# A change to a kernel

A Trainium2 kernel in Tile for eight cores. Each change is traced through the code before it is run; then its result is given, and at the end why.

## The inputs

From the reference program:

~~~python
D_MODEL = 1024
BATCH = 1
SEQ = 1024
DEPTH = 2
HEAD_DIM = 64
A_HEADS = 4
A_QK = 2 * HEAD_DIM
A_V = 2 * HEAD_DIM
A_WIDTH = A_HEADS * A_V
B_HEADS = 8
B_DIM = HEAD_DIM
B_WIDTH = B_HEADS * B_DIM
DILATED_BRANCHES = ((128, 1), (512, 4), (2048, 16))
ATTN_BLOCK = 128
EVEN_IN = 2 * A_HEADS * A_QK + A_WIDTH + 3 * B_WIDTH
C_HEADS = 4
C_DK = D_MODEL // 2 // C_HEADS
C_DV = D_MODEL // C_HEADS
C_GATE_RANK = 16
C_TAU = 16.0
C_CHUNK = 64
ODD_IN = 2 * C_HEADS * C_DK + 2 * C_HEADS * C_DV + C_GATE_RANK
FFN_HIDDEN = -(-8 * D_MODEL // (3 * 256)) * 256
N_EVEN = (DEPTH + 1) // 2
N_ODD = DEPTH // 2
EPS = 1e-6
kernel_name = "hybrid_diffattn_dilated_gla_block"
f32 = jnp.float32
_drawn_inputs = setup_float32
def setup_float32(seed: int = 0) -> dict:
    key = jax.random.key(0)
    ks = jax.random.split(key, 20)
    def w(k, shape, fan_in, gain=1.0):
        return jax.random.normal(k, shape, f32) * (gain * fan_in ** -0.5)
    return {
        "x": jax.random.normal(ks[0], (BATCH, SEQ, D_MODEL), f32),
        "c": jax.random.normal(ks[1], (BATCH, D_MODEL), f32),
        "ada_w": w(ks[2], (DEPTH, D_MODEL, 6 * D_MODEL), D_MODEL, 0.5),
        "ada_b": 0.01 * jax.random.normal(ks[3], (DEPTH, 6 * D_MODEL), f32),
        "norm_g": 1.0 + 0.02 * jax.random.normal(ks[4], (DEPTH, 4, D_MODEL), f32),
        "ev_w_in": w(ks[5], (N_EVEN, D_MODEL, EVEN_IN), D_MODEL),
        "ev_lambda": 0.1 * jax.random.normal(ks[6], (N_EVEN, 4, HEAD_DIM), f32),
        "ev_subln_g": 1.0 + 0.02 * jax.random.normal(ks[7], (N_EVEN, A_V), f32),
        "ev_w_out": w(ks[8], (N_EVEN, A_WIDTH + B_WIDTH, D_MODEL), A_WIDTH + B_WIDTH),
        "od_w_in": w(ks[9], (N_ODD, D_MODEL, ODD_IN), D_MODEL),
        "od_w_g2": w(ks[10], (N_ODD, C_GATE_RANK, C_HEADS * C_DK), C_GATE_RANK),
        "od_b_g2": 0.1 * jax.random.normal(ks[11], (N_ODD, C_HEADS * C_DK), f32),
        "od_head_g": 1.0 + 0.02 * jax.random.normal(ks[12], (N_ODD, C_DV), f32),
        "od_w_out": w(ks[13], (N_ODD, C_HEADS * C_DV, D_MODEL), C_HEADS * C_DV),
        "ffn_w_gate": w(ks[14], (DEPTH, D_MODEL, FFN_HIDDEN), D_MODEL),
        "ffn_w_up": w(ks[15], (DEPTH, D_MODEL, FFN_HIDDEN), D_MODEL),
        "ffn_w_down": w(ks[16], (DEPTH, FFN_HIDDEN, D_MODEL), FFN_HIDDEN),
    }
def setup_float32(seed=0):
    import zlib
    import numpy as np
    out = dict(_drawn_inputs(seed))
    spreads = {}
    factors = {}
    for name, (base, spread) in spreads.items():
        noise = np.random.default_rng([zlib.crc32(name.encode()), seed]).standard_normal(out[name].shape)
        drawn = base * np.exp(spread * noise) if base else spread * noise
        out[name] = __import__('jax').numpy.asarray(drawn.astype(out[name].dtype))
    for name, factor in factors.items():
        out[name] = (out[name] * factor).astype(out[name].dtype)
    return out
def setup_inputs():
    return {k: jnp.asarray(v).astype(jnp.bfloat16) for k, v in setup_float32(0).items()}
~~~

## The kernel

This version passes the check below. Parts that the changes do not touch are left out, as marked.

~~~python
import functools
import math
import numpy as np
from concourse import bass, mybir
from concourse.libnrt import (
    TRN2_NUM_CORES_PER_NODE,
    PhysicalAddress,
    get_dma_mask_from_physical,
    logical_to_physical_core_id,
)
from concourse.kernels.custom_comms.operand import DstId, remote_transfer
NODE = TRN2_NUM_CORES_PER_NODE
BF = mybir.dt.bfloat16
F32 = mybir.dt.float32
ACT = mybir.ActivationFunctionType
ALU = mybir.AluOpType
AX = mybir.AxisListType
GR = [list(range(8))]
EPS = 1e-6
D = 1024
HID = 1408
MT = HID // 128
NEG = -1.0e30
EXP_SET = "natural_log_exp_and_others"
SILU_SET = "silu_and_others"
LAM_INIT = 0.8 - 0.6 * math.exp(0.0)
def input_shard_spec():
    return {
        "ffn_w_gate": (None, None, "hbm"),
        "ffn_w_up": (None, None, "hbm"),
        "ffn_w_down": (None, "hbm", None),
        "od_w_out": (None, "hbm", None),
        "od_w_g2": (None, None, "hbm"),
        "od_b_g2": (None, "hbm"),
    }
@functools.cache
def phys_of(par):
    return [logical_to_physical_core_id(lg, par, trn_type="TRN2") for lg in range(NODE)]
def arms(tc):
    n = NODE if phys_of(0) == phys_of(1) else 4 * NODE
    for arm in tc.SwitchCoreId([mybir.EngineType.Pool], n=n):
        ph = phys_of(arm.node_id_4 & 1)
        lg = arm.logical % NODE
        base = lg - lg % 8
        yield lg % 8, ph[lg], [ph[base + i] for i in range(8)]
# ... lines 46 to 48 left out
    for pd, dst, src in sorted(items, key=lambda it: bin(get_dma_mask_from_physical(ps, it[0])).count("1")):
# ... lines 50 to 58 left out
def exchange(tc, shared, plan_of, total, per):
    with tc.collective(replica_groups=GR, shared_outs=shared, sems=1, alternate_barrier_sems=True) as cc:
        for r, ps, ph in arms(tc):
            items = [(ph[q], dst, src) for q, dst, src in plan_of(r)]
            cc.remote_dma_fused(sends(cc.sems[0].sem, ps, items, per))
        cc.wait_inc(cc.sems[0], total, acquire=shared)
def bcast(tc, dst, src, **kw):
    with tc.collective(replica_groups=GR, shared_outs=[dst], sems=1) as cc:
        inc = cc.remote_dma_broadcast_einops(dst, src, remote_sem=cc.sems[0], **kw)
        cc.wait_inc(cc.sems[0], inc, acquire=[dst])
# ... lines 69 to 74 left out
    core = np.zeros((8, 8), np.float32)
    for r in range(8):
        core[r, 0] = -(2.0 ** (-2.0 * (r // 2 + 1)))
        core[r, 1] = -(2.0 ** (-1.0 * (r + 1)))
        for q in range(3):
            core[r, 2 + q] = 1.0 if q < r // 2 else 0.0
        core[r, 5] = r % 2
        core[r, 6] = 1 - r % 2
# ... lines 83 to 95 left out
def kernel(tc, ins, outs):
    nc = tc.nc
    out = outs[0]
    x_in = ins["x"][0]
    V, S, G, T = nc.vector, nc.scalar, nc.gpsimd, nc.tensor
    mb_np, core_np, u_np, m_np = const_arrays()
    mb_d = nc.inline_tensor(mb_np, name="mb_tab")
    core_d = nc.inline_tensor(core_np, name="core_tab")
    u_d = nc.inline_tensor(u_np, name="u_tab")
    m_d = nc.inline_tensor(m_np, name="m_tab")
    id_d = nc.inline_tensor(np.eye(128, dtype=np.float32), name="id_tab")
    pid = nc.partition_id()
    par = pid % 2
    from contextlib import ExitStack
    with ExitStack() as es:
        pp = es.enter_context(tc.sbuf_pool(name="persist", bufs=1))
        ps = es.enter_context(tc.psum_pool(name="psum", bufs=1))
        def PA(name, dt=F32):
            return ps.tile([128, 1024], F32, name=name, tag="A", bufs=2)
        def PB(name, shape=(128, 512), dt=F32):
            return ps.tile(list(shape), dt, name=name, tag="B", bufs=4)
        def load(dst, src, eng=None):
            return (eng or nc.sync).dma_start(out=dst, in_=src)
        ident_f = pp.tile([128, 128], F32, name="ident_f")
        ident = pp.tile([128, 128], BF, name="ident")
        tri = pp.tile([128, 128], F32, name="tri")
        U4 = pp.tile([128, 512], BF, name="U4")
        core = pp.tile([128, 8], F32, name="core")
        cols = pp.tile([128, 72], F32, name="cols")
        mods = pp.tile([128, 2, 48], F32, name="mods")
        wg0 = pp.tile([128, 8, HID], BF, name="wg", tag="wg")
        wu0 = pp.tile([128, 8, HID], BF, name="wu", tag="wu")
        wd0 = pp.tile([128, MT, D], BF, name="wd", tag="wd")
        x_f = pp.tile([128, D], F32, name="x_f")
        x_b = pp.tile([128, D], BF, name="x_b")
        t_row = pp.tile([128, D], F32, name="t_row")
        A_row = [pp.tile([128, D], BF, name=f"A_row{i}") for i in range(2)]
        junk = pp.tile([128, D], BF, name="junk")
        diag = pp.tile([128, 128], BF, name="diag")
        hT_own = pp.tile([128, 8, 128], BF, name="hT_own")
        one1 = pp.tile([1, 1], BF, name="one1")
        epst = pp.tile([128, 1], F32, name="epst")
        def preload(which):
            tc.keep_in_program_order(S.preload_act_table_set(which))
# ... lines 140 to 142 left out
        def gate(dst, dep):
            V.tensor_copy(dst[0:1], dep[0:1])
        def rstd2(ssq, name):
            b_ = pp.tile([128, 1], F32, name=name + "b", tag="rs_b", bufs=2)
            r = pp.tile([128, 1], F32, name=name, tag="rs_r", bufs=2)
            S.activation(b_[:], ssq[:, 1:2], ACT.Identity, scale=1.0 / D, bias=epst[:, 0:1])
            S.activation(r[:], ssq[:, 0:1], ACT.Ln, scale=1.0 / D, bias=b_[:, 0:1])
            S.activation(r[:], r[:], ACT.Exp, scale=-0.5)
            return r
# ... lines 152 to 164 left out
        def post_norm(yh, arow, name, stats=True):
            ssq = pp.tile([128, 2], F32, name=name + "ssq", tag="ssq2", bufs=2)
            hs = [slice(0, 512), slice(512, 1024)]
            for h in range(2):
                S.activation(junk[:, hs[h]], yh[h][:], ACT.Square, accum_out=ssq[:, h:h + 1])
            for h in (1, 0):
                V.tensor_tensor(t_row[:, hs[h]], yh[h][:], arow[:, hs[h]], ALU.mult)
            r = rstd2(ssq, name + "r")
            ssx = pp.tile([128, 2], F32, name=name + "ssx", tag="ssx", bufs=2)
            for h in range(2):
                V.scalar_tensor_tensor(x_b[:, hs[h]], t_row[:, hs[h]], r[:, 0:1], x_f[:, hs[h]], ALU.mult, ALU.add)
                if stats:
                    S.activation(junk[:, hs[h]], x_b[:, hs[h]], ACT.Square, accum_out=ssx[:, h:h + 1])
            state["r"] = r
            return ssx
        def x_update():
            V.scalar_tensor_tensor(x_f[:], t_row[:], state["r"][:, 0:1], x_f[:], ALU.mult, ALU.add)
        def row_bcast(dst, colv, name):
            cb = pp.tile([128, 8], BF, name=name + "cb", tag="cb", bufs=2)
            V.tensor_copy(cb[:], colv)
            for hf in range(2):
                p = PB(f"{name}{hf}", (128, 4, 128))
                for c in range(4):
                    T.matmul(p[:, c, :], cb[:, hf * 4 + c:hf * 4 + c + 1].to_broadcast([128, 128]), ident[:], start=True, stop=True)
                (V.tensor_copy if hf else S.copy)(dst[:, hf * 512:(hf + 1) * 512], p[:].rearrange("p c t -> p (c t)"))
        def ffn(layer, g, u, d, arow, sp, ssx, last, after=None):
            gcol = sp.tile([128, 8], F32, name=f"gcol{layer}")
            h_par = sp.tile([128, 8, 128], BF, name=f"hpar{layer}")
# ... lines 193 to 201 left out
            for hi, h in enumerate((hT_own, h_par)):
                act = sp.tile([128, MT, 128], BF, name=f"act{layer}{hi}")
                acts.append(act)
                for m0 in range(0, MT, 4):
# ... lines 206 to 213 left out
                    sg = sp.tile([128, 512], F32, name=f"sg{layer}{hi}{m0}", tag="sg", bufs=2)
# ... lines 215 to 217 left out
            dsend = sp.tile([128, D], BF, name=f"dsend{layer}")
            drecv = sp.tile([128, D], BF, name=f"drecv{layer}")
# ... lines 220 to 234 left out
        q1 = p1.enter_context(tc.sbuf_pool(name="ph1", bufs=1))
        cT = q1.tile([128, 8], BF, name="cT")
        load(cT[:], ins["c"][0].rearrange("(p j) -> p j", j=8))
        xb = q1.tile([128, 8, D], BF, name="xb", tag="xb")
        def load_x(t):
            load(xb[:, t:t + 1], x_in[t * 128:(t + 1) * 128].rearrange("(b p) d -> p b d", p=128))
        load_x(0)
        load_x(1)
        ada_a = q1.tile([128, 8, 256], BF, name="ada_a")
        load(ada_a[:], ins["ada_w"][0].rearrange("(p j) n -> p j n", j=8)[:, :, bass.ds(pid * 256, 256)])
        adab = q1.tile([1, 1536], BF, name="adab")
        load(adab[:, 0:256], ins["ada_b"][0:1, bass.ds(pid * 256, 256)])
        load(x_b[:], x_in[bass.ds(pid * 128, 128), :])
        load(ident_f[:], id_d[:, :])
        load_x(2)
        load(core[:], core_d[bass.ds(pid, 1), :].to_broadcast([128, 8]))
        wq = q1.tile([128, 8, 449], BF, name="wq")
        V.memset(wq[:, :, 384:385], 0.0)
        win = ins["ev_w_in"][0].rearrange("(c p) n -> p c n", p=128)
        hd2 = (pid // 2) * 128
        def load_wq(o, base, wd_):
            load(wq[:, :, o:o + wd_], win[:, :, bass.ds(base, wd_)])
        load_wq(0, 0 + pid * 64, 64)
        load_wq(64, 1536 + pid * 64, 64)
        load_wq(128, 512 + pid * 64, 64)
        load_wq(192, 2048 + pid * 64, 64)
        rows = q1.tile([72, 128], F32, name="rows")
        rows_b = q1.tile([72, 128], BF, name="rows_b")
        V.memset(rows_b[:], 0.0)
        TB = q1.tile([128, 1024], F32, name="TB")
        TA = q1.tile([128, 1024], F32, name="TA")
        lamr = q1.tile([128, 4, 64], BF, name="lamr")
        U4f = q1.tile([128, 512], F32, name="U4f", tag="sn", bufs=3)
        lp = q1.tile([128, 2, 64], F32, name="lp")
        ls = q1.tile([128, 2], F32, name="ls")
        nlam = q1.tile([128, 1], F32, name="nlam")
        G.iota(TA[:], pattern=[[-1, 1024]], base=896, channel_multiplier=1, allow_small_or_imprecise_dtypes=True)
        V.tensor_copy(ident[:], ident_f[:])
        ce = q1.tile([128, 8], F32, name="ce")
        cs = q1.tile([128, 8], BF, name="cs")
        S.activation(ce[:], cT[:], ACT.Exp, scale=-1.0)
        V.tensor_scalar(ce[:], ce[:], 1.0, None, ALU.add)
        V.reciprocal(ce[:], ce[:])
        V.tensor_tensor(cs[:], ce[:], cT[:], ALU.mult)
        def mod_cols(pm, i0, a, b0, n):
            for m in range(n):
                for j in range(8):
                    T.matmul(pm[:, i0 + m:i0 + m + 1], a[:, j, m * 128:(m + 1) * 128], cs[:, j:j + 1], start=j == 0, stop=False)
                T.matmul(pm[:, i0 + m:i0 + m + 1], adab[0:1, b0 + m * 128:b0 + (m + 1) * 128], one1[:], start=False, stop=True)
        pm0 = PB("pm0")
        mod_cols(pm0, 0, ada_a, 0, 2)
        mr0 = q1.tile([128, 8, 3], F32, name="mr0")
        ms0 = q1.tile([128, 3], F32, name="ms0")
        S.activation(junk[:], x_b[:], ACT.Square, accum_out=ms0[:, 2:3])
        V.tensor_copy(ms0[:, 0:2], pm0[:, 0:2])
        bcast(tc, mr0[:], ms0[:], repeat="R p f -> S p R f")
        for t in range(3, 8):
            gate(xb[:, t, 0:1], ms0[:, 0:1])
            load_x(t)
        load(rows_b[0:64, :], ins["norm_g"].rearrange("l i (c p) -> (l i c) p", p=128))
        load(rows_b[64:65, :], ins["ev_subln_g"][:, :])
        load(rows_b[65:67, :], ins["od_head_g"][0].rearrange("(c p) -> c p", p=128))
        load_wq(256, 1024 + hd2, 128)
        load_wq(385, 2560 + pid * 64, 64)
        load(TB[:], mb_d[:, :])
        load(lamr[:], ins["ev_lambda"][:, :, :].to_broadcast([128, 4, 64]))
        load(adab[:, 256:768], ins["ada_b"][0:1, bass.ds(2048 + pid * 512, 512)])
        load(adab[:, 768:1536], ins["ada_b"][1:2, bass.ds(pid * 768, 768)])
        load(tri[:], m_d[:, :])
        load(U4f[:], u_d[:, :])
        V.tensor_copy(mods[:, 0, 0:16].rearrange("p (r f) -> p r f", r=8), mr0[:, :, 0:2])
        tbx = q1.tile([128, 1024], F32, name="tbx", tag="sn", bufs=3)
        G.tensor_scalar(tbx[:], TA[:], core[:, 1:2], None, ALU.mult)
        G.tensor_scalar(TA[:], TA[:], core[:, 0:1], None, ALU.mult)
        G.affine_select(out=TA[:], in_=TA[:], pattern=[[-1, 1024]], compare_op=ALU.is_ge, fill=NEG, base=896, channel_multiplier=1)
        G.tensor_tensor(TB[:], TB[:], tbx[:], ALU.add)
        ssq8 = q1.tile([128, 8], F32, name="ssq8")
        lr8 = q1.tile([128, 8], F32, name="lr8")
        r8 = q1.tile([128, 8], F32, name="r8")
        h1T = q1.tile([128, 8, 1024], BF, name="h1T")
        for t in range(8):
            if t < 3:
                jv = q1.tile([128, D], BF, name=f"jv{t}", tag="p", bufs=3)
                if t == 1:
                    S.activation(jv[:], xb[:, t, :], ACT.Square, accum_out=ssq8[:, t:t + 1])
                else:
                    V.tensor_tensor_reduce(jv[:], xb[:, t, :], xb[:, t, :], 1.0, 0.0, ALU.mult, ALU.add, ssq8[:, t:t + 1])
                S.activation(lr8[:, t:t + 1], ssq8[:, t:t + 1], ACT.Ln, scale=1.0 / D, bias=epst[:, 0:1])
                S.activation(r8[:, t:t + 1], lr8[:, t:t + 1], ACT.Exp, scale=-0.5)
            elif t == 3:
                S.activation(lr8[:, 3:8], mr0[:, 3:8, 2], ACT.Ln, scale=1.0 / D, bias=epst[:, 0:1])
                S.activation(r8[:, 3:8], lr8[:, 3:8], ACT.Exp, scale=-0.5)
            dg = q1.tile([128, 128], BF, name=f"dg{t}", tag="dg", bufs=3)
            V.tensor_scalar(dg[:], ident[:], r8[:, t:t + 1], None, ALU.mult)
            for hf in range(2):
                p = PB(f"h1p{t}{hf}", (128, 4, 128))
                for c in range(4):
                    T.matmul(p[:, c, :], xb[:, t, (hf * 4 + c) * 128:(hf * 4 + c + 1) * 128], dg[:], start=True, stop=True)
                if hf:
                    V.tensor_copy(h1T[:, 4:8, t * 128:(t + 1) * 128], p[:])
                else:
                    S.copy(h1T[:, 0:4, t * 128:(t + 1) * 128], p[:])
        V.tensor_copy(rows[:], rows_b[:])
        pr = PB("prows")
        T.transpose(pr[:, 0:72], rows[:], ident_f[0:72, 0:72])
        V.tensor_copy(cols[:], pr[:, 0:72])
        a1 = q1.tile([128, 8], F32, name="a1")
        shb = q1.tile([128, 8], BF, name="shb")
        V.scalar_tensor_tensor(a1[:], mods[:, 0, 8:16], 1.0, cols[:, 0:8], ALU.add, ALU.mult)
        V.tensor_copy(shb[:], mods[:, 0, 0:8])
        qkb = q1.tile([128, 2], F32, name="qkb")
        vb = q1.tile([128, 193], F32, name="vb")
        pb1 = PB("pb1")
        for i in range(2):
            for k in range(8):
                T.matmul(pb1[:, i:i + 1], wq[:, k, i * 128:(i + 1) * 128], shb[:, k:k + 1], start=k == 0, stop=k == 7)
        V.tensor_scalar(qkb[:, 0:1], pb1[:, 0:1], 0.125, None, ALU.mult)
        V.tensor_copy(qkb[:, 1:2], pb1[:, 1:2])
        for k in range(8):
            V.tensor_scalar(wq[:, k, 0:256], wq[:, k, 0:256], a1[:, k:k + 1], None, ALU.mult)
        qT = q1.tile([128, 1024], BF, name="qT")
        kT = q1.tile([128, 1024], BF, name="kT")
        vs = q1.tile([128, 8, 193], BF, name="vs")
        def proj_qk0(n):
            for i, (dst, o, sc) in enumerate(((qT, 0, 0.125), (kT, 128, 1.0))):
                p = PB(f"qk{o}{n}")
                for k in range(8):
                    T.matmul(p[:], wq[:, k, o:o + 128], h1T[:, k, n * 512:(n + 1) * 512], start=k == 0, stop=k == 7)
                S.activation(dst[:, n * 512:(n + 1) * 512], p[:], ACT.Identity, bias=qkb[:, i:i + 1], scale=sc)
        def v_prep():
            pb2 = PB("pb2")
            for k in range(8):
                T.matmul(pb2[:, 0:193], shb[:, k:k + 1].to_broadcast([128, 128]), wq[:, k, 256:449], start=k == 0, stop=k == 7)
            V.tensor_copy(vb[:], pb2[:, 0:193])
            V.memset(vb[:, 128:129], 1.0)
            for k in range(8):
                V.tensor_scalar(wq[:, k, 256:449], wq[:, k, 256:449], a1[:, k:k + 1], None, ALU.mult)
        def proj_v0(t):
            p = PB(f"vp{t}", (128, 2, 193))
            for i in range(2):
                for k in range(8):
                    T.matmul(p[:, i, :], h1T[:, k, (t + i) * 128:(t + i + 1) * 128], wq[:, k, 256:449], start=k == 0, stop=k == 7)
            V.tensor_tensor(vs[:, t:t + 2, :], p[:], vb[:].unsqueeze(1).to_broadcast([128, 2, 193]), ALU.add)
        V.tensor_copy(U4[:], U4f[:])
        wo0 = q1.tile([128, 8, D], BF, name="wo0")
        ada_r = q1.tile([128, 8, 1280], BF, name="ada_r", tag="xb")
        load(ada_r[:, :, 0:512], ins["ada_w"][0].rearrange("(p j) n -> p j n", j=8)[:, :, bass.ds(2048 + pid * 512, 512)])
        load(ada_r[:, :, 512:1280], ins["ada_w"][1].rearrange("(p j) n -> p j n", j=8)[:, :, bass.ds(pid * 768, 768)])
        gate(wo0[:, 0, 0:1], shb[:, 0:1])
        load(wo0[:], ins["ev_w_out"][0].rearrange("(c p) n -> p c n", p=128))
        for a in range(0, 8, 2):
            gate(wg0[:, a, 0:1], shb[:, 0:1])
            load(wg0[:, a:a + 2], ins["ffn_w_gate"][0, a * 128:(a + 2) * 128].rearrange("(c p) n -> p c n", p=128))
        for a in range(0, 8, 2):
            gate(wu0[:, a, 0:1], shb[:, 0:1])
            load(wu0[:, a:a + 2], ins["ffn_w_up"][0, a * 128:(a + 2) * 128].rearrange("(c p) n -> p c n", p=128))
        o_send = q1.tile([128, 8, 192], BF, name="o_send")
        o_recv = q1.tile([128, 8, 192], BF, name="o_recv")
        items = [(qb, hd) for qb in range(7, -1, -1) for hd in range(2)]
        heads = ((0, TA, 0, 128, 128, 0), (64, TB, 128, 64, 0, 128))
        live = {}
        def att_scores(i):
            qb, hd = items[i]
            hb, tab = heads[hd][:2]
            nk = (qb + 1) * 128
            sp_ = PA(f"s{qb}{hb}")
            for n0 in range(0, nk, 512):
                n1 = min(n0 + 512, nk)
                T.matmul(sp_[:, n0:n1], qT[hb:hb + 64, qb * 128:(qb + 1) * 128], kT[hb:hb + 64, n0:n1], start=True, stop=True)
            sn = t_row if i % 5 == 3 else x_f if i % 5 == 4 else q1.tile([128, 1024], F32, name=f"sn{qb}{hb}", tag="sn", bufs=3)
            nm = q1.tile([128, 1], F32, name=f"nm{qb}{hb}", tag="nm", bufs=4)
            V.tensor_tensor_reduce(sn[:, :nk], sp_[:, :nk], tab[:, 896 - qb * 128:1024], -1.0, 3.0e38, ALU.add, ALU.min, nm[:])
            pr_ = junk if i % 4 == 3 else q1.tile([128, 1024], BF, name=f"p{qb}{hb}", tag="p", bufs=3)
            S.activation(pr_[:, :nk], sn[:, :nk], ACT.Exp, bias=nm[:], scale=-1.0)
            live[i] = pr_
        def att_flip(i):
            qb, hd = items[i]
            pr_ = live[i]
            ptp = PB(f"ptp{qb}{hd}", (128, 8, 128), BF)
            for b in range(qb + 1):
                T.transpose(ptp[:, b, :], pr_[:, b * 128:(b + 1) * 128], ident[:])
            pt = q1.tile([128, 8, 128], BF, name=f"pt{qb}{hd}", tag="pt", bufs=3)
            if hd and qb % 2:
                V.tensor_copy(pt[:, :qb + 1, :], ptp[:, :qb + 1, :])
            else:
                S.copy(pt[:, :qb + 1, :], ptp[:, :qb + 1, :])
            live[i] = pt
        def att_out(i):
            qb, hd = items[i]
            pt = live.pop(i)
            _, _, vo, vw, dc, oo = heads[hd]
            po = PB(f"po{qb}{hd}", (128, 130))
            for b in range(qb + 1):
                T.matmul(po[:, 0:vw + 1], pt[:, b, :], vs[:, b, vo:vo + vw + 1], start=b == 0, stop=b == qb)
            rc = q1.tile([128, 1], F32, name=f"rc{qb}{hd}", tag="rc", bufs=4)
            V.reciprocal(rc[:], po[:, dc:dc + 1])
            v0 = 0 if dc else 1
            V.tensor_scalar(o_send[:, qb, oo:oo + vw], po[:, v0:v0 + vw], rc[:, 0:1], None, ALU.mult)
        rowL1 = [pp.tile([128, D], BF, name=f"rowL1{i}") for i in range(2)]
        gtmp = q1.tile([128, 8], F32, name="gtmp")
        sub_c = pp.tile([128, 1], F32, name="sub_c")
        def make_row(l, which, dst):
            V.scalar_tensor_tensor(gtmp[:], mods[:, l, 16 + 24 * which:24 + 24 * which], 1.0,
                                   cols[:, l * 32 + 8 + 16 * which:l * 32 + 16 + 16 * which], ALU.add, ALU.mult)
            row_bcast(dst[:], gtmp[:], f"rb{l}{which}")
        ms1 = q1.tile([128, 10], F32, name="ms1")
        mr1 = q1.tile([128, 8, 10], F32, name="mr1")
        def mods_rest(m):
            pm1 = PB(f"pm1{m}")
            for i in range(m, m + 2):
                for j in range(8):
                    T.matmul(pm1[:, i:i + 1], ada_r[:, j, i * 128:(i + 1) * 128], cs[:, j:j + 1], start=j == 0, stop=False)
                T.matmul(pm1[:, i:i + 1], adab[0:1, 256 + i * 128:256 + (i + 1) * 128], one1[:], start=False, stop=True)
            V.tensor_copy(ms1[:, m:m + 2], pm1[:, m:m + 2])
        N_ = len(items)
        with tc.manual_schedule(engines={mybir.EngineType.PE}):
            proj_qk0(0)
            proj_qk0(1)
            att_scores(0)
            att_scores(1)
            v_prep()
            proj_v0(0)
            proj_v0(2)
            att_scores(2)
            proj_v0(4)
            proj_v0(6)
            att_flip(0)
            for s_ in range(5):
                att_scores(s_ + 3)
                att_flip(s_ + 1)
                att_out(s_)
                mods_rest(2 * s_)
        bcast(tc, mr1[:], ms1[:], repeat="R p f -> S p R f")
        with tc.manual_schedule(engines={mybir.EngineType.PE}):
            for s_ in range(5, N_):
                if s_ + 3 < N_:
                    att_scores(s_ + 3)
                if s_ + 1 < N_:
                    att_flip(s_ + 1)
                att_out(s_)
                if s_ == 12:
# ... lines 476 to 490 left out
        ya = q1.tile([128, 4, 128], BF, name="ya", tag="sn", bufs=3)
        s4 = q1.tile([128, 4], F32, name="s4")
        yb = q1.tile([128, 8, 128], BF, name="yb", tag="p", bufs=3)
        yT = q1.tile([128, 8, 128], BF, name="yT", tag="pt", bufs=3)
# ... lines 495 to 509 left out
        py = [PB(f"py{n}") for n in range(2)]
# ... lines 511 to 524 left out
        od = q2.tile([128, 8, 1552], BF, name="od")
        wo1 = q2.tile([128, 4, D], BF, name="wo1")
        wg1 = q2.tile([128, 8, HID], BF, name="wg1")
        wg2b = q2.tile([17, 256], BF, name="wg2b")
# ... lines 529 to 543 left out
        wu1 = pp.tile([128, 8, HID], BF, name="wu1", tag="wu")
        wd1 = pp.tile([128, MT, D], BF, name="wd1", tag="wd")
        with tc.sbuf_pool(name="gla", bufs=1) as g:
            gcol = g.tile([128, 8], F32, name="gcolo")
            V.scalar_tensor_tensor(gcol[:], mods[:, 1, 8:16], 1.0, cols[:, 32:40], ALU.add, ALU.mult)
            norm_T(ssx, gcol, mods[:, 1, 0:8], lambda c: hT_own[:, c, :], "o1")
            h_par = g.tile([128, 8, 128], BF, name="hpo")
            exchange(tc, [h_par[:]], lambda r: [(r ^ 1, h_par[:], hT_own[:])], 16, 16)
            hs = (hT_own, h_par)
            glT = g.tile([32, 2, 128], BF, name="glT")
# ... lines 554 to 556 left out
            az = g.tile([128, 2, 256], F32, name="az")
            la = g.tile([128, 2, 256], BF, name="la")
            gq = g.tile([128, 2, 2, 128], BF, name="gq")
            gk = g.tile([128, 2, 2, 128], BF, name="gk")
            gv = g.tile([128, 2, 512], BF, name="gv")
            sr = g.tile([128, 2, 512], F32, name="sr")
            pqk = {}
            def gates(s_):
                for k in range(8):
                    T.matmul(pgl[0:16, s_, :], od[:, k, 1536:1552], hs[s_][:, k, :], start=k == 0, stop=k == 7)
                V.tensor_copy(glT[0:16, s_, :], pgl[0:16, s_, :])
                T.matmul(pz[:, s_, :], glT[0:17, s_, :], wg2b[:], start=True, stop=True)
                S.activation(az[:, s_, :], pz[:, s_, :], ACT.Abs)
                S.activation(az[:, s_, :], az[:, s_, :], ACT.Exp, scale=-1.0)
                S.activation(az[:, s_, :], az[:, s_, :], ACT.Ln, bias=1.0)
                V.scalar_tensor_tensor(la[:, s_, :], pz[:, s_, :], 0.0, az[:, s_, :], ALU.min, ALU.subtract)
            def proj_qk(nm_, s_, o, dst, sc):
                p = PB(f"p{nm_}{s_}", (128, 2, 128))
                for h in range(2):
                    for k in range(8):
                        T.matmul(p[:, h, :], od[:, k, o + h * 128:o + (h + 1) * 128], hs[s_][:, k, :], start=k == 0, stop=k == 7)
                V.tensor_scalar(dst[:, :, s_, :], p[:], sc, None, ALU.mult)
            def proj_v(s_):
                p = PB(f"pv{s_}")
                for k in range(8):
                    T.matmul(p[:], hs[s_][:, k, :], od[:, k, 512:1024], start=k == 0, stop=k == 7)
                V.tensor_copy(gv[:, s_, :], p[:])
            def proj_r(s_):
                p = PB(f"prr{s_}")
                for k in range(8):
                    T.matmul(p[:], hs[s_][:, k, :], od[:, k, 1024:1536], start=k == 0, stop=k == 7)
                S.activation(sr[:, s_, :], p[:], ACT.Silu)
# ... lines 589 to 598 left out
            E = g.tile([128, 2, 2, 5, 128], BF, name="E")
            Dk = g.tile([128, 2, 2], F32, name="Dk")
            cD = g.tile([128, 2, 2], F32, name="cD")
            aD = g.tile([128, 2, 2], F32, name="aD")
            D1 = g.tile([128, 2, 2], F32, name="D1")
            kE = g.tile([128, 2, 2, 128], BF, name="kE")
            kn = g.tile([128, 2, 2, 128], BF, name="kn")
            LS = g.tile([128, 514], BF, name="LS")
            LR = g.tile([128, 4, 514], BF, name="LR")
            G.memset(LR[:], 0.0)
            pb = []
            for h in range(2):
                p = ps.tile([128, 2, 4, 128], F32, name=f"pb{h}", tag="A", bufs=2)
# ... lines 612 to 632 left out
            def state_plan(r):
                return [(q, LR[:, r // 2], LS[:]) for q in range(8) if q % 2 == r % 2 and q != r]
# ... lines 635 to 647 left out
            qB = g.tile([128, 2, 2, 128], BF, name="qB")
            qt = g.tile([128, 2, 2, 128], BF, name="qt")
            kt = g.tile([128, 2, 2, 128], BF, name="kt")
            kU = g.tile([128, 2, 2, 128], BF, name="kU")
            ko = g.tile([128, 2, 2, 64], BF, name="ko")
            qo = g.tile([128, 2, 2, 64], BF, name="qo")
# ... lines 654 to 659 left out
            at = g.tile([128, 2, 2, 128], BF, name="at")
            ax = g.tile([128, 2, 2, 128], BF, name="ax")
# ... lines 662 to 682 left out
            am = g.tile([128, 3, 2, 2], F32, name="am")
            fD = g.tile([128, 2, 2], F32, name="fD")
# ... lines 685 to 690 left out
            ss = g.tile([128, 2, 2], F32, name="ss")
            ro = g.tile([128, 2, 2], F32, name="ro")
            go = g.tile([128, 2, 512], BF, name="go")
            gT = g.tile([128, 2, 4, 128], BF, name="gT")
            dsend = g.tile([128, D], BF, name="dsendo")
            drecv = g.tile([128, D], BF, name="drecvo")
            yo = []
            for s_ in (1, 0):
                for q in (2, 1, 0):
                    for h in range(2):
                        qc = g.tile([128, 128], BF, name=f"qc{s_}{q}{h}", tag="qc", bufs=6)
# ... lines 702 to 728 left out
        with tc.sbuf_pool(name="f1", bufs=1) as sp1:
            every = sp1.tile([128, 7, D], BF, name="every")
# ... lines 731 to 744 left out
~~~

## The check

Each version is built for the chip and then run in the instruction-level simulator with its race detector on. The run must end, and the outputs must be finite and agree with the reference within bounds. A version can fail by a data race, a semaphore race, a deadlock, NaN or inf, wrong values, a read of memory that it has not written, or a refusal by the build. The simulator fills memory that was never written with NaN and refuses most reads of bytes that still belong to an earlier tile. Tile gives a tile its slot at its first write; tiles of one tag take their slots in the order in which the code first writes them, while other ready work may be reordered; a deadlock over slots is found when the kernel is built.

## Change 1, to the kernel above

~~~diff
--- before.py
+++ after.py
@@ -233,134 +233,94 @@
             return post_norm(pd, arow, f"pf{layer}", not last)
         p1 = es.enter_context(ExitStack())
         q1 = p1.enter_context(tc.sbuf_pool(name="ph1", bufs=1))
+        order3 = {mybir.EngineType.PE, mybir.EngineType.DVE, mybir.EngineType.Activation, mybir.EngineType.SP}
         cT = q1.tile([128, 8], BF, name="cT")
-        load(cT[:], ins["c"][0].rearrange("(p j) -> p j", j=8))
         xb = q1.tile([128, 8, D], BF, name="xb", tag="xb")
-        def load_x(t):
-            load(xb[:, t:t + 1], x_in[t * 128:(t + 1) * 128].rearrange("(b p) d -> p b d", p=128))
-        load_x(0)
-        load_x(1)
-        ada_a = q1.tile([128, 8, 256], BF, name="ada_a")
-        load(ada_a[:], ins["ada_w"][0].rearrange("(p j) n -> p j n", j=8)[:, :, bass.ds(pid * 256, 256)])
-        adab = q1.tile([1, 1536], BF, name="adab")
-        load(adab[:, 0:256], ins["ada_b"][0:1, bass.ds(pid * 256, 256)])
-        load(x_b[:], x_in[bass.ds(pid * 128, 128), :])
-        load(ident_f[:], id_d[:, :])
-        load_x(2)
-        load(core[:], core_d[bass.ds(pid, 1), :].to_broadcast([128, 8]))
-        wq = q1.tile([128, 8, 449], BF, name="wq")
-        V.memset(wq[:, :, 384:385], 0.0)
-        win = ins["ev_w_in"][0].rearrange("(c p) n -> p c n", p=128)
-        hd2 = (pid // 2) * 128
-        def load_wq(o, base, wd_):
-            load(wq[:, :, o:o + wd_], win[:, :, bass.ds(base, wd_)])
-        load_wq(0, 0 + pid * 64, 64)
-        load_wq(64, 1536 + pid * 64, 64)
-        load_wq(128, 512 + pid * 64, 64)
-        load_wq(192, 2048 + pid * 64, 64)
         rows = q1.tile([72, 128], F32, name="rows")
         rows_b = q1.tile([72, 128], BF, name="rows_b")
-        V.memset(rows_b[:], 0.0)
+        ada_a = q1.tile([128, 8, 256], BF, name="ada_a")
+        adab = q1.tile([1, 1536], BF, name="adab")
+        wq = q1.tile([128, 8, 449], BF, name="wq")
         TB = q1.tile([128, 1024], F32, name="TB")
         TA = q1.tile([128, 1024], F32, name="TA")
         lamr = q1.tile([128, 4, 64], BF, name="lamr")
         U4f = q1.tile([128, 512], F32, name="U4f", tag="sn", bufs=3)
+        tbx = q1.tile([128, 1024], F32, name="tbx", tag="sn", bufs=3)
         lp = q1.tile([128, 2, 64], F32, name="lp")
         ls = q1.tile([128, 2], F32, name="ls")
         nlam = q1.tile([128, 1], F32, name="nlam")
-        G.iota(TA[:], pattern=[[-1, 1024]], base=896, channel_multiplier=1, allow_small_or_imprecise_dtypes=True)
-        V.tensor_copy(ident[:], ident_f[:])
         ce = q1.tile([128, 8], F32, name="ce")
         cs = q1.tile([128, 8], BF, name="cs")
-        S.activation(ce[:], cT[:], ACT.Exp, scale=-1.0)
-        V.tensor_scalar(ce[:], ce[:], 1.0, None, ALU.add)
-        V.reciprocal(ce[:], ce[:])
-        V.tensor_tensor(cs[:], ce[:], cT[:], ALU.mult)
-        def mod_cols(pm, i0, a, b0, n):
-            for m in range(n):
-                for j in range(8):
-                    T.matmul(pm[:, i0 + m:i0 + m + 1], a[:, j, m * 128:(m + 1) * 128], cs[:, j:j + 1], start=j == 0, stop=False)
-                T.matmul(pm[:, i0 + m:i0 + m + 1], adab[0:1, b0 + m * 128:b0 + (m + 1) * 128], one1[:], start=False, stop=True)
-        pm0 = PB("pm0")
-        mod_cols(pm0, 0, ada_a, 0, 2)
         mr0 = q1.tile([128, 8, 3], F32, name="mr0")
         ms0 = q1.tile([128, 3], F32, name="ms0")
-        S.activation(junk[:], x_b[:], ACT.Square, accum_out=ms0[:, 2:3])
-        V.tensor_copy(ms0[:, 0:2], pm0[:, 0:2])
-        bcast(tc, mr0[:], ms0[:], repeat="R p f -> S p R f")
-        for t in range(3, 8):
-            gate(xb[:, t, 0:1], ms0[:, 0:1])
-            load_x(t)
-        load(rows_b[0:64, :], ins["norm_g"].rearrange("l i (c p) -> (l i c) p", p=128))
-        load(rows_b[64:65, :], ins["ev_subln_g"][:, :])
-        load(rows_b[65:67, :], ins["od_head_g"][0].rearrange("(c p) -> c p", p=128))
-        load_wq(256, 1024 + hd2, 128)
-        load_wq(385, 2560 + pid * 64, 64)
-        load(TB[:], mb_d[:, :])
-        load(lamr[:], ins["ev_lambda"][:, :, :].to_broadcast([128, 4, 64]))
-        load(adab[:, 256:768], ins["ada_b"][0:1, bass.ds(2048 + pid * 512, 512)])
-        load(adab[:, 768:1536], ins["ada_b"][1:2, bass.ds(pid * 768, 768)])
-        load(tri[:], m_d[:, :])
-        load(U4f[:], u_d[:, :])
-        V.tensor_copy(mods[:, 0, 0:16].rearrange("p (r f) -> p r f", r=8), mr0[:, :, 0:2])
-        tbx = q1.tile([128, 1024], F32, name="tbx", tag="sn", bufs=3)
-        G.tensor_scalar(tbx[:], TA[:], core[:, 1:2], None, ALU.mult)
-        G.tensor_scalar(TA[:], TA[:], core[:, 0:1], None, ALU.mult)
-        G.affine_select(out=TA[:], in_=TA[:], pattern=[[-1, 1024]], compare_op=ALU.is_ge, fill=NEG, base=896, channel_multiplier=1)
-        G.tensor_tensor(TB[:], TB[:], tbx[:], ALU.add)
+        ms1 = q1.tile([128, 10], F32, name="ms1")
+        mr1 = q1.tile([128, 8, 10], F32, name="mr1")
+        a1 = q1.tile([128, 8], F32, name="a1")
+        shb = q1.tile([128, 8], BF, name="shb")
         ssq8 = q1.tile([128, 8], F32, name="ssq8")
         lr8 = q1.tile([128, 8], F32, name="lr8")
         r8 = q1.tile([128, 8], F32, name="r8")
         h1T = q1.tile([128, 8, 1024], BF, name="h1T")
-        for t in range(8):
-            if t < 3:
-                jv = q1.tile([128, D], BF, name=f"jv{t}", tag="p", bufs=3)
-                if t == 1:
-                    S.activation(jv[:], xb[:, t, :], ACT.Square, accum_out=ssq8[:, t:t + 1])
-                else:
-                    V.tensor_tensor_reduce(jv[:], xb[:, t, :], xb[:, t, :], 1.0, 0.0, ALU.mult, ALU.add, ssq8[:, t:t + 1])
-                S.activation(lr8[:, t:t + 1], ssq8[:, t:t + 1], ACT.Ln, scale=1.0 / D, bias=epst[:, 0:1])
-                S.activation(r8[:, t:t + 1], lr8[:, t:t + 1], ACT.Exp, scale=-0.5)
-            elif t == 3:
-                S.activation(lr8[:, 3:8], mr0[:, 3:8, 2], ACT.Ln, scale=1.0 / D, bias=epst[:, 0:1])
-                S.activation(r8[:, 3:8], lr8[:, 3:8], ACT.Exp, scale=-0.5)
-            dg = q1.tile([128, 128], BF, name=f"dg{t}", tag="dg", bufs=3)
-            V.tensor_scalar(dg[:], ident[:], r8[:, t:t + 1], None, ALU.mult)
+        qkb = q1.tile([128, 2], F32, name="qkb")
+        vb = q1.tile([128, 193], F32, name="vb")
+        qT = q1.tile([128, 1024], BF, name="qT")
+        kT = q1.tile([128, 1024], BF, name="kT")
+        vs = q1.tile([128, 8, 193], BF, name="vs")
+        wo0 = q1.tile([128, 8, D], BF, name="wo0")
+        o_send = q1.tile([128, 8, 192], BF, name="o_send")
+        o_recv = q1.tile([128, 8, 192], BF, name="o_recv")
+        gtmp = q1.tile([128, 8], F32, name="gtmp")
+        rowL1 = [pp.tile([128, D], BF, name=f"rowL1{i}") for i in range(2)]
+        sub_c = pp.tile([128, 1], F32, name="sub_c")
+        win = ins["ev_w_in"][0].rearrange("(c p) n -> p c n", p=128)
+        hd2 = (pid // 2) * 128
+        heads = ((0, TA, 0, 128), (64, TB, 128, 64))
+        items = [(qb, hd) for qb in range(7, -1, -1) for hd in range(2)]
+        N_ = len(items)
+        live = {}
+        def load_x(t):
+            load(xb[:, t:t + 1], x_in[t * 128:(t + 1) * 128].rearrange("(b p) d -> p b d", p=128))
+        def load_wq(o, base, wd_):
+            load(wq[:, :, o:o + wd_], win[:, :, bass.ds(base, wd_)])
+        def mod_cols(pm, i0, a, a0, b0, n):
+            for m in range(n):
+                for j in range(8):
+                    T.matmul(pm[:, i0 + m:i0 + m + 1], a[:, j, a0 + m * 128:a0 + (m + 1) * 128], cs[:, j:j + 1], start=j == 0, stop=False)
+                T.matmul(pm[:, i0 + m:i0 + m + 1], adab[0:1, b0 + m * 128:b0 + (m + 1) * 128], one1[:], start=False, stop=True)
+        def square_sum(t, eng):
+            jv = q1.tile([128, D], BF, name=f"jv{t}", tag="p", bufs=3)
+            if eng == "S":
+                S.activation(jv[:], xb[:, t, :], ACT.Square, accum_out=ssq8[:, t:t + 1])
+            else:
+                V.tensor_tensor_reduce(jv[:], xb[:, t, :], xb[:, t, :], 1.0, 0.0, ALU.mult, ALU.add, ssq8[:, t:t + 1])
+        def rstd8(a, b, src):
+            S.activation(lr8[:, a:b], src, ACT.Ln, scale=1.0 / D, bias=epst[:, 0:1])
+            S.activation(r8[:, a:b], lr8[:, a:b], ACT.Exp, scale=-0.5)
+        dgs = {}
+        def make_dg(t):
+            dgs[t] = q1.tile([128, 128], BF, name=f"dg{t}", tag="dg", bufs=3)
+            V.tensor_scalar(dgs[t][:], ident[:], r8[:, t:t + 1], None, ALU.mult)
+        def flip_x(t):
             for hf in range(2):
                 p = PB(f"h1p{t}{hf}", (128, 4, 128))
                 for c in range(4):
-                    T.matmul(p[:, c, :], xb[:, t, (hf * 4 + c) * 128:(hf * 4 + c + 1) * 128], dg[:], start=True, stop=True)
-                if hf:
-                    V.tensor_copy(h1T[:, 4:8, t * 128:(t + 1) * 128], p[:])
-                else:
-                    S.copy(h1T[:, 0:4, t * 128:(t + 1) * 128], p[:])
-        V.tensor_copy(rows[:], rows_b[:])
-        pr = PB("prows")
-        T.transpose(pr[:, 0:72], rows[:], ident_f[0:72, 0:72])
-        V.tensor_copy(cols[:], pr[:, 0:72])
-        a1 = q1.tile([128, 8], F32, name="a1")
-        shb = q1.tile([128, 8], BF, name="shb")
-        V.scalar_tensor_tensor(a1[:], mods[:, 0, 8:16], 1.0, cols[:, 0:8], ALU.add, ALU.mult)
-        V.tensor_copy(shb[:], mods[:, 0, 0:8])
-        qkb = q1.tile([128, 2], F32, name="qkb")
-        vb = q1.tile([128, 193], F32, name="vb")
-        pb1 = PB("pb1")
-        for i in range(2):
-            for k in range(8):
-                T.matmul(pb1[:, i:i + 1], wq[:, k, i * 128:(i + 1) * 128], shb[:, k:k + 1], start=k == 0, stop=k == 7)
-        V.tensor_scalar(qkb[:, 0:1], pb1[:, 0:1], 0.125, None, ALU.mult)
-        V.tensor_copy(qkb[:, 1:2], pb1[:, 1:2])
-        for k in range(8):
-            V.tensor_scalar(wq[:, k, 0:256], wq[:, k, 0:256], a1[:, k:k + 1], None, ALU.mult)
-        qT = q1.tile([128, 1024], BF, name="qT")
-        kT = q1.tile([128, 1024], BF, name="kT")
-        vs = q1.tile([128, 8, 193], BF, name="vs")
+                    T.matmul(p[:, c, :], xb[:, t, (hf * 4 + c) * 128:(hf * 4 + c + 1) * 128], dgs[t][:], start=True, stop=True)
+                (V.tensor_copy if hf else S.copy)(h1T[:, hf * 4:hf * 4 + 4, t * 128:(t + 1) * 128], p[:])
         def proj_qk0(n):
             for i, (dst, o, sc) in enumerate(((qT, 0, 0.125), (kT, 128, 1.0))):
                 p = PB(f"qk{o}{n}")
                 for k in range(8):
                     T.matmul(p[:], wq[:, k, o:o + 128], h1T[:, k, n * 512:(n + 1) * 512], start=k == 0, stop=k == 7)
                 S.activation(dst[:, n * 512:(n + 1) * 512], p[:], ACT.Identity, bias=qkb[:, i:i + 1], scale=sc)
+        def qk_prep():
+            pb1 = PB("pb1")
+            for i in range(2):
+                for k in range(8):
+                    T.matmul(pb1[:, i:i + 1], wq[:, k, i * 128:(i + 1) * 128], shb[:, k:k + 1], start=k == 0, stop=k == 7)
+            V.tensor_scalar(qkb[:, 0:1], pb1[:, 0:1], 0.125, None, ALU.mult)
+            V.tensor_copy(qkb[:, 1:2], pb1[:, 1:2])
+            for k in range(8):
+                V.tensor_scalar(wq[:, k, 0:256], wq[:, k, 0:256], a1[:, k:k + 1], None, ALU.mult)
         def v_prep():
             pb2 = PB("pb2")
             for k in range(8):
@@ -375,24 +335,6 @@
                 for k in range(8):
                     T.matmul(p[:, i, :], h1T[:, k, (t + i) * 128:(t + i + 1) * 128], wq[:, k, 256:449], start=k == 0, stop=k == 7)
             V.tensor_tensor(vs[:, t:t + 2, :], p[:], vb[:].unsqueeze(1).to_broadcast([128, 2, 193]), ALU.add)
-        V.tensor_copy(U4[:], U4f[:])
-        wo0 = q1.tile([128, 8, D], BF, name="wo0")
-        ada_r = q1.tile([128, 8, 1280], BF, name="ada_r", tag="xb")
-        load(ada_r[:, :, 0:512], ins["ada_w"][0].rearrange("(p j) n -> p j n", j=8)[:, :, bass.ds(2048 + pid * 512, 512)])
-        load(ada_r[:, :, 512:1280], ins["ada_w"][1].rearrange("(p j) n -> p j n", j=8)[:, :, bass.ds(pid * 768, 768)])
-        gate(wo0[:, 0, 0:1], shb[:, 0:1])
-        load(wo0[:], ins["ev_w_out"][0].rearrange("(c p) n -> p c n", p=128))
-        for a in range(0, 8, 2):
-            gate(wg0[:, a, 0:1], shb[:, 0:1])
-            load(wg0[:, a:a + 2], ins["ffn_w_gate"][0, a * 128:(a + 2) * 128].rearrange("(c p) n -> p c n", p=128))
-        for a in range(0, 8, 2):
-            gate(wu0[:, a, 0:1], shb[:, 0:1])
-            load(wu0[:, a:a + 2], ins["ffn_w_up"][0, a * 128:(a + 2) * 128].rearrange("(c p) n -> p c n", p=128))
-        o_send = q1.tile([128, 8, 192], BF, name="o_send")
-        o_recv = q1.tile([128, 8, 192], BF, name="o_recv")
-        items = [(qb, hd) for qb in range(7, -1, -1) for hd in range(2)]
-        heads = ((0, TA, 0, 128, 128, 0), (64, TB, 128, 64, 0, 128))
-        live = {}
         def att_scores(i):
             qb, hd = items[i]
             hb, tab = heads[hd][:2]
@@ -404,7 +346,12 @@
             sn = t_row if i % 5 == 3 else x_f if i % 5 == 4 else q1.tile([128, 1024], F32, name=f"sn{qb}{hb}", tag="sn", bufs=3)
             nm = q1.tile([128, 1], F32, name=f"nm{qb}{hb}", tag="nm", bufs=4)
             V.tensor_tensor_reduce(sn[:, :nk], sp_[:, :nk], tab[:, 896 - qb * 128:1024], -1.0, 3.0e38, ALU.add, ALU.min, nm[:])
-            pr_ = junk if i % 4 == 3 else q1.tile([128, 1024], BF, name=f"p{qb}{hb}", tag="p", bufs=3)
+            live[i] = (sn, nm)
+        def att_exp(i):
+            qb, hd = items[i]
+            nk = (qb + 1) * 128
+            sn, nm = live[i]
+            pr_ = junk if i % 4 == 3 else q1.tile([128, 1024], BF, name=f"p{qb}{hd}", tag="p", bufs=3)
             S.activation(pr_[:, :nk], sn[:, :nk], ACT.Exp, bias=nm[:], scale=-1.0)
             live[i] = pr_
         def att_flip(i):
@@ -422,57 +369,142 @@
         def att_out(i):
             qb, hd = items[i]
             pt = live.pop(i)
-            _, _, vo, vw, dc, oo = heads[hd]
-            po = PB(f"po{qb}{hd}", (128, 130))
+            _, _, vo, vw = heads[hd]
+            if hd == 0:
+                live["po"] = PB(f"po{qb}", (128, 194))
+            po = live["po"]
             for b in range(qb + 1):
-                T.matmul(po[:, 0:vw + 1], pt[:, b, :], vs[:, b, vo:vo + vw + 1], start=b == 0, stop=b == qb)
-            rc = q1.tile([128, 1], F32, name=f"rc{qb}{hd}", tag="rc", bufs=4)
-            V.reciprocal(rc[:], po[:, dc:dc + 1])
-            v0 = 0 if dc else 1
-            V.tensor_scalar(o_send[:, qb, oo:oo + vw], po[:, v0:v0 + vw], rc[:, 0:1], None, ALU.mult)
-        rowL1 = [pp.tile([128, D], BF, name=f"rowL1{i}") for i in range(2)]
-        gtmp = q1.tile([128, 8], F32, name="gtmp")
-        sub_c = pp.tile([128, 1], F32, name="sub_c")
+                T.matmul(po[:, 129 * hd:129 * hd + vw + 1], pt[:, b, :], vs[:, b, vo:vo + vw + 1], start=b == 0, stop=b == qb)
+            if hd:
+                rc = q1.tile([128, 2], F32, name=f"rc{qb}", tag="rc", bufs=4)
+                V.reciprocal(rc[:], po[:, 128:130])
+                V.tensor_scalar(o_send[:, qb, 0:128], po[:, 0:128], rc[:, 0:1], None, ALU.mult)
+                V.tensor_scalar(o_send[:, qb, 128:192], po[:, 130:194], rc[:, 1:2], None, ALU.mult)
+        def mods_rest(m):
+            pm1 = PB(f"pm1{m}")
+            mod_cols(pm1, 0, ada_r, m * 128, 256 + m * 128, 2)
+            V.tensor_copy(ms1[:, m:m + 2], pm1[:, 0:2])
+        def att_step(s_):
+            if s_ + 3 < N_:
+                att_scores(s_ + 3)
+            if s_ + 1 < N_:
+                att_flip(s_ + 1)
+            att_out(s_)
+            if s_ + 3 < N_:
+                att_exp(s_ + 3)
         def make_row(l, which, dst):
             V.scalar_tensor_tensor(gtmp[:], mods[:, l, 16 + 24 * which:24 + 24 * which], 1.0,
                                    cols[:, l * 32 + 8 + 16 * which:l * 32 + 16 + 16 * which], ALU.add, ALU.mult)
             row_bcast(dst[:], gtmp[:], f"rb{l}{which}")
-        ms1 = q1.tile([128, 10], F32, name="ms1")
-        mr1 = q1.tile([128, 8, 10], F32, name="mr1")
-        def mods_rest(m):
-            pm1 = PB(f"pm1{m}")
-            for i in range(m, m + 2):
-                for j in range(8):
-                    T.matmul(pm1[:, i:i + 1], ada_r[:, j, i * 128:(i + 1) * 128], cs[:, j:j + 1], start=j == 0, stop=False)
-                T.matmul(pm1[:, i:i + 1], adab[0:1, 256 + i * 128:256 + (i + 1) * 128], one1[:], start=False, stop=True)
-            V.tensor_copy(ms1[:, m:m + 2], pm1[:, m:m + 2])
-        N_ = len(items)
-        with tc.manual_schedule(engines={mybir.EngineType.PE}):
+        G.iota(TA[:], pattern=[[-1, 1024]], base=896, channel_multiplier=1, allow_small_or_imprecise_dtypes=True)
+        with tc.manual_schedule(engines=order3):
+            V.memset(rows_b[:], 0.0)
+            V.memset(wq[:, :, 384:385], 0.0)
+            load(cT[:], ins["c"][0].rearrange("(p j) -> p j", j=8))
+            load(ident_f[:], id_d[:, :])
+            load_x(0)
+            load(rows_b[0:64, :], ins["norm_g"].rearrange("l i (c p) -> (l i c) p", p=128))
+            load(rows_b[64:65, :], ins["ev_subln_g"][:, :])
+            load(rows_b[65:67, :], ins["od_head_g"][0].rearrange("(c p) -> c p", p=128))
+            load(ada_a[:], ins["ada_w"][0].rearrange("(p j) n -> p j n", j=8)[:, :, bass.ds(pid * 256, 256)])
+            load(adab[:, 0:256], ins["ada_b"][0:1, bass.ds(pid * 256, 256)])
+            load(x_b[:], x_in[bass.ds(pid * 128, 128), :])
+            load_x(1)
+            load_x(2)
+            load(core[:], core_d[bass.ds(pid, 1), :].to_broadcast([128, 8]))
+            load_wq(0, 0 + pid * 64, 64)
+            load_wq(64, 1536 + pid * 64, 64)
+            S.activation(ce[:], cT[:], ACT.Exp, scale=-1.0)
+            V.tensor_scalar(ce[:], ce[:], 1.0, None, ALU.add)
+            V.reciprocal(ce[:], ce[:])
+            V.tensor_tensor(cs[:], ce[:], cT[:], ALU.mult)
+            V.tensor_copy(ident[:], ident_f[:])
+            square_sum(0, "V")
+            rstd8(0, 1, ssq8[:, 0:1])
+            make_dg(0)
+            V.tensor_copy(rows[:], rows_b[:])
+            pr = PB("prows")
+            T.transpose(pr[:, 0:72], rows[:], ident_f[0:72, 0:72])
+            V.tensor_copy(cols[:], pr[:, 0:72])
+            flip_x(0)
+            pm0 = PB("pm0")
+            mod_cols(pm0, 0, ada_a, 0, 0, 2)
+            V.tensor_copy(ms0[:, 0:2], pm0[:, 0:2])
+            S.activation(junk[:], x_b[:], ACT.Square, accum_out=ms0[:, 2:3])
+        bcast(tc, mr0[:], ms0[:], repeat="R p f -> S p R f")
+        G.tensor_scalar(tbx[:], TA[:], core[:, 1:2], None, ALU.mult)
+        G.tensor_scalar(TA[:], TA[:], core[:, 0:1], None, ALU.mult)
+        G.affine_select(out=TA[:], in_=TA[:], pattern=[[-1, 1024]], compare_op=ALU.is_ge, fill=NEG, base=896, channel_multiplier=1)
+        with tc.manual_schedule(engines=order3):
+            for t in range(3, 8):
+                gate(xb[:, t, 0:1], ms0[:, 0:1])
+            load_wq(128, 512 + pid * 64, 64)
+            load_wq(192, 2048 + pid * 64, 64)
+            for t in range(3, 8):
+                load_x(t)
+            load_wq(256, 1024 + hd2, 128)
+            load_wq(385, 2560 + pid * 64, 64)
+            load(TB[:], mb_d[:, :])
+            G.tensor_tensor(TB[:], TB[:], tbx[:], ALU.add)
+            load(lamr[:], ins["ev_lambda"][:, :, :].to_broadcast([128, 4, 64]))
+            load(adab[:, 256:768], ins["ada_b"][0:1, bass.ds(2048 + pid * 512, 512)])
+            load(adab[:, 768:1536], ins["ada_b"][1:2, bass.ds(pid * 768, 768)])
+            load(tri[:], m_d[:, :])
+            load(U4f[:], u_d[:, :])
+            square_sum(1, "S")
+            square_sum(2, "V")
+            rstd8(1, 2, ssq8[:, 1:2])
+            rstd8(2, 3, ssq8[:, 2:3])
+            make_dg(1)
+            make_dg(2)
+            flip_x(1)
+            flip_x(2)
+            rstd8(3, 8, mr0[:, 3:8, 2])
+            V.tensor_copy(mods[:, 0, 0:16].rearrange("p (r f) -> p r f", r=8), mr0[:, :, 0:2])
+            V.scalar_tensor_tensor(a1[:], mods[:, 0, 8:16], 1.0, cols[:, 0:8], ALU.add, ALU.mult)
+            V.tensor_copy(shb[:], mods[:, 0, 0:8])
+            make_dg(3)
+            make_dg(4)
+            qk_prep()
+            flip_x(3)
+            flip_x(4)
+            make_dg(5)
+            make_dg(6)
             proj_qk0(0)
+            flip_x(5)
+            make_dg(7)
+            flip_x(6)
+            flip_x(7)
+            ada_r = q1.tile([128, 8, 1280], BF, name="ada_r", tag="xb")
+            load(ada_r[:, :, 0:512], ins["ada_w"][0].rearrange("(p j) n -> p j n", j=8)[:, :, bass.ds(2048 + pid * 512, 512)])
+            load(ada_r[:, :, 512:1280], ins["ada_w"][1].rearrange("(p j) n -> p j n", j=8)[:, :, bass.ds(pid * 768, 768)])
+            load(wo0[:], ins["ev_w_out"][0].rearrange("(c p) n -> p c n", p=128))
+            for a in range(0, 8, 2):
+                load(wg0[:, a:a + 2], ins["ffn_w_gate"][0, a * 128:(a + 2) * 128].rearrange("(c p) n -> p c n", p=128))
+            for a in range(0, 8, 2):
+                load(wu0[:, a:a + 2], ins["ffn_w_up"][0, a * 128:(a + 2) * 128].rearrange("(c p) n -> p c n", p=128))
             proj_qk0(1)
             att_scores(0)
+            v_prep()
             att_scores(1)
-            v_prep()
             proj_v0(0)
             proj_v0(2)
+            att_exp(0)
+            att_exp(1)
             att_scores(2)
             proj_v0(4)
             proj_v0(6)
+            att_exp(2)
+            V.tensor_copy(U4[:], U4f[:])
             att_flip(0)
             for s_ in range(5):
-                att_scores(s_ + 3)
-                att_flip(s_ + 1)
-                att_out(s_)
+                att_step(s_)
                 mods_rest(2 * s_)
         bcast(tc, mr1[:], ms1[:], repeat="R p f -> S p R f")
-        with tc.manual_schedule(engines={mybir.EngineType.PE}):
+        with tc.manual_schedule(engines=order3):
             for s_ in range(5, N_):
-                if s_ + 3 < N_:
-                    att_scores(s_ + 3)
-                if s_ + 1 < N_:
-                    att_flip(s_ + 1)
-                att_out(s_)
-                if s_ == 12:
+                att_step(s_)
+                if s_ == 10:
                     V.tensor_tensor(lp[:], lamr[:, 0::2, :], lamr[:, 1::2, :], ALU.mult)
                     V.reduce_sum(ls[:], lp[:], AX.X)
                     S.activation(ls[:], ls[:], ACT.Exp)
~~~

### Trace

1. The diff, hunk by hunk.
 - Hunk 1 adds `order3` (PE, DVE, Activation, SP) and moves nearly all phase-1 tile declarations to the top. The inline loads and arithmetic become helpers: `square_sum`, `rstd8`, `make_dg`, `flip_x`, `qk_prep`. `mod_cols` gains an `a0` argument, and `heads` shrinks to four fields.
 - Hunk 2 removes the U4 copy, the loads of `ada_r`, `wo0`, `wg0` and `wu0`, and the gates on the last three.
 - Hunk 3 splits `att_exp` from `att_scores`; `live[i]` holds `(sn, nm)` in between.
 - Hunk 4 lets both heads of a query block share one `po` bank (tag B), widens `rc` to two columns, adds `att_step`, narrows `pm1`, and writes the whole issue order into two `manual_schedule(engines=order3)` blocks. The tail block moves from `s_ == 12` to `s_ == 10`.

2. New names and closures. `mod_cols(pm0, 0, ada_a, 0, 0, 2)` reads columns 0:256 of `ada_a` and bias 0:256. `mods_rest(m)` passes `a0 = m * 128`, `b0 = 256 + m * 128`: m=0 gives weights 0:256 and bias 256:512; m=4 gives 512:768 and 768:1024; m=8 gives 1024:1280 and 1280:1536. These equal the old indices. `pm1` now fills columns 0 and 1, and `ms1[:, m:m + 2], pm1[:, 0:2]` follows. `ada_r` is bound in the second part of the program, before the first `mods_rest` call, so the closure finds it. No fault.

3. Does every first read follow its write? `epst` and `one1` are filled in lines not printed and not changed. `ident` is copied from `ident_f` before `make_dg(0)`. `cols` comes from `pr` before `a1`. `wq` 0:128 is loaded in the first block and 128:256 in the second before `qk_prep`; 256:384 and 385:449 are loaded before `v_prep`, and column 384 is memset. `proj_qk0(0)` reads h1T columns 0:512, which are t=0..3: `flip_x(0..3)` all precede it. `proj_qk0(1)` needs t=4..7; `flip_x(7)` precedes it. `r8` 3:8 comes from `rstd8(3, 8, mr0[:, 3:8, 2])`, before `make_dg(3)`. All bytes are covered.

4. Tag "dg", three slots. dg0, dg1 and dg2 fill them. dg3 and dg4 need `flip_x(0)` and `flip_x(1)`, earlier in PE order. dg5 and dg6 need flips 2 and 3, issued before them. dg7 needs flip 4, likewise earlier. The tag closes without a cycle.

5. Tag "sn", three slots, the place where strict DVE order matters. First writes in code order: `tbx` (Pool), `U4f` (SP load), then sn for i=0, 1, 2. i=0 takes the third slot. i=1 needs one back: `tbx` ends at `G.tensor_tensor(TB[:], TB[:], tbx[:], ALU.add)`, which waits only on the TB load, earlier on SP. i=2: U4f is still held, because `V.tensor_copy(U4[:], U4f[:])` comes later on DVE. If this allocation had to wait for U4f, DVE would wait on itself. However, Tile hands out slots from a free pool, and `att_exp(0)` and `att_exp(1)` stand before `att_scores(2)`; the first sn is read only by `att_exp(0)`, on ACT. ACT reaches it once DVE has done `att_scores(0)`. So i=2 takes the slot of i=0. i=3 and i=4 use `t_row` and `x_f`; i=5 comes in step 2, after the U4 copy. No cycle under pool allocation.

6. Tag "p", three slots, plus `junk`. jv0 to jv2 have no reader, so they end with their own writes. p for i=0, 1, 2 follows; i=3 uses `junk`, whose Square write is long done. i=4 in step 1 needs p0, read by `att_flip(0)` before the loop. i=5 (step 2) needs p1, read by the flip in step 0. i=7 reuses `junk` in step 4, after `att_flip(3)` in step 2. i=15 runs in step 12, after `att_flip(11)` in step 10. Each release precedes its need.

7. The live dictionary. Step 0 runs scores(3), flip(1), out(0), exp(3). Flip(1) reads `live[1]`, already a tile since `att_exp(1)`. Step 1: flip(2), with `att_exp(2)` done before the loop. Step s needs exp(s+1), issued in step s-2. Step 12 has scores(15), step 13 only flip(14), out(13), step 15 only out(15). No tuple reaches `att_flip`. Four `nm` slots suffice, as exp(s+3) closes each step.

8. The shared `po`. Head 0 writes columns 0:129 with vs 0:129; column 128 is the sum over the ones column (`V.memset(vb[:, 128:129], 1.0)`). Head 1 writes 129:194 with vs 128:193, so 129 is the sum and 130:194 the 64 values. `rc` takes 128:130; the outputs use 0:128 with rc 0 and 130:194 with rc 1. Does head 1's `start` harm head 0? The Trainium skill says `first_mm` clears only has-written bits in the bank, not data, and head 0's group is finished: its sums remain readable. 194 fp32 is 776 bytes, inside one bank. The reciprocal and the two multiplies have one PSUM input each and SBUF scalar pointers. Legal and numerically the same.

9. Tag B, four banks, with `po` held across two steps. Between head 0 and head 1 come `pm1`, the next `ptp`, then the head 1 matmuls into the same `po`. DVE order in step 0: reduce of scores(3), flip(1) copy where it is DVE's (qb=7, hd=1: yes), no output, then the `pm1` copy. Step 1: reduce of scores(4), output of `po`. Everything PE needs in the gap is drained by instructions that do not wait on the later `po` output. At `s_ == 10` (qb=2, hd=0) `po` is held; three banks remain.

10. A cycle among the ordered engines in the setup? PE flip 1 needs dg1 (DVE), which needs r8 (ACT), which needs the ACT square of xb 1. dg2 needs r8 of 2, whose square is earlier on DVE. Then ACT waits for `mr0`, which depends on the `ms0` that each core wrote in the first block. `qk_prep` needs `shb`, before it on DVE. The five `gate` writes need only `ms0`, and SP's `load_x(3..7)` wait for them. On SP, `ada_r` waits for xb's last reader, `flip_x(7)`; that PE work needs no later SP load. TB, U4f and `wq` 256:449 are queued ahead of `ada_r`.

11. Removed gates. `wo0`, `wg0` and `wu0` were gated to delay the loads, through a one-element write to their own tiles. Nothing earlier reads those tiles; `wg0` and `wu0` are the first users of their tags in the printed code. Their readers still wait on the DMA through Tile's semaphores. Only timing changes.

12. The tail block at `s_ == 10`. `lamr` is loaded long before; `lp`, `ls`, `gtmp`, `sub_c` and `rowL1` exist. Readers of `mr1` wait for the second broadcast, whose source `ms1` is complete after `mods_rest(8)` in the first loop. Lines 476 to 490 are left out. A write of `x_f` there would be overwritten by scores(14) in step 11, but no printed line shows one. The old `heads` fields have no other printed user.

13. Space: the tile set is the same, with `rc` from 4 to 8 bytes under the padding; no growth worth a sum.

14. Forecast. No printed line gives a race, an unwritten read or a wrong index. The riskiest new access is the sn slot for `att_scores(2)` under strict DVE order, closed by `att_exp(0)` standing before it; the unprinted tail leaves some doubt. A pass is expected, with a slot deadlock as the likeliest failure.

Verdict before the run: it passes the check (chance of passing: 75 in 100).

### Result

The version passed the check.

## Why change 1 passed

A near version read memory that it had not written, or went out of bounds:

~~~text
concourse.bass_interp.WorkerFailure: Worker process crashed during simulation: 1 (exit code 1), 4 (exit code 1), 7 (exit code 1)
Worker 1 raised RuntimeError: Attempt to read data for sbuf tensor TB_140 (id: 33) accessed memory that's uninitialized
(The other workers' errors are in this exception's `raised`, and on stderr.)
~~~

From that version to this one:

~~~diff
--- before.py
+++ after.py
@@ -436,5 +436,4 @@
         G.tensor_scalar(TA[:], TA[:], core[:, 0:1], None, ALU.mult)
         G.affine_select(out=TA[:], in_=TA[:], pattern=[[-1, 1024]], compare_op=ALU.is_ge, fill=NEG, base=896, channel_multiplier=1)
-        G.tensor_tensor(TB[:], TB[:], tbx[:], ALU.add)
         with tc.manual_schedule(engines=order3):
             for t in range(3, 8):
@@ -447,4 +446,5 @@
             load_wq(385, 2560 + pid * 64, 64)
             load(TB[:], mb_d[:, :])
+            G.tensor_tensor(TB[:], TB[:], tbx[:], ALU.add)
             load(lamr[:], ins["ev_lambda"][:, :, :].to_broadcast([128, 4, 64]))
             load(adab[:, 256:768], ins["ada_b"][0:1, bass.ds(2048 + pid * 512, 512)])
~~~

The rule is in the code's trace order and in how Tile tracks dependencies: a read waits for writers traced before it. A load traced after the read cannot supply that read; it can only be ordered behind it.

The place that the near version broke was the bias table `TB`. The rewrite moved its load into the second `manual_schedule` block, while the Pool work on `tbx` and `TA` was lifted out ahead of that block. In the near version `G.tensor_tensor(TB[:], TB[:], tbx[:], ALU.add)` was lifted with it, so it read `TB` before any traced write. The run says so: worker 1 raised "Attempt to read data for sbuf tensor TB_140" accessed uninitialized memory. Workers 4 and 7 crashed too, likely for the same reason.

This version traces the add directly after `load(TB[:], mb_d[:, :])`. The add therefore depends on that DMA, although Pool is not among the engines in `order3`. The add's other input, `tbx`, is written earlier on Pool from `TA` and `core`, and `core` is loaded in the first block. The kernel before the change had the same protection: the load of `TB` stood before the add.

On a chip. No chip run of this version is shown, and a pass in the simulator leaves that open.

The trace in hindsight. The forecast was right. The deciding fact appears only in step 5, in passing: the add stands behind "the TB load, earlier on SP". Step 3, which asks whether first reads follow their writes, lists `wq`, `h1T`, `r8` and others and ends "All bytes are covered" without testing `TB`.

Step 5 is false in saying the add "waits only on the TB load": it also reads `tbx`, which `G.tensor_scalar(tbx[:], TA[:], core[:, 1:2], None, ALU.mult)` writes.

Step 1 miscounts: the diff opens three `manual_schedule(engines=order3)` blocks, not two, and it does not narrow `pm1`, whose two columns only move to 0 and 1.

The pass settles, for the build and simulator, the doubt over the slot for `att_scores(2)`. Step 12 rested on left-out lines, and step 3 left the writers of `epst` and `one1` unseen.

To carry over. When loads are moved into a new issue-order block, check that every compute instruction left or moved outside it, on whatever engine, is still traced after the load of each tile that it reads, including a tile that it updates in place.
